# A change to a kernel

A Trainium2 kernel in Tile for eight cores. Each change is traced through the code before it is run; then its result is given, and at the end why.

## The inputs

From the reference program:

~~~python
D_MODEL = 1024
BATCH = 1
SEQ = 512
DEPTH = 1
N_META = 16
BLOCK = 128
PAD = BLOCK - N_META
CHUNK = 64
HG_HEADS = D_MODEL // 128
HG_DK = 128
HG_DV = 128
HG_KDIM = HG_HEADS * HG_DK
HG_WIDTH = HG_HEADS * HG_DV
DA_HEADS = D_MODEL // 128
DA_D = 64
DA_WIDTH = DA_HEADS * 2 * DA_D
ROPE_DIM = DA_D // 4
ROPE_THETA = 500000.0
EPS = 1e-6
PROJ_SIZES = (HG_KDIM, HG_KDIM, HG_WIDTH, HG_WIDTH,
              DA_WIDTH, DA_WIDTH, DA_WIDTH, DA_WIDTH, D_MODEL, D_MODEL)
PROJ_WIDTH = sum(PROJ_SIZES)
kernel_name = "hgrn2_diffattn_gated_hybrid"
_drawn_inputs = setup_float32
def setup_float32(seed: int = 0) -> dict:
    key = jax.random.key(0)
    ks = jax.random.split(key, 14)
    f32 = jnp.float32
    nrm = lambda k, shape, s: jax.random.normal(k, shape, f32) * s
    return {
        "x": nrm(ks[0], (BATCH, SEQ, D_MODEL), 1.0),
        "meta_tokens": nrm(ks[1], (N_META, D_MODEL), 1.0),
        "norm_g": 1.0 + nrm(ks[2], (DEPTH, D_MODEL), 0.02),
        "w_in": nrm(ks[3], (DEPTH, D_MODEL, PROJ_WIDTH), D_MODEL ** -0.5),
        "hg_lb_logits": nrm(ks[4], (DEPTH + 1, HG_KDIM), 0.5),
        "hg_norm_g": 1.0 + nrm(ks[5], (DEPTH, HG_DV), 0.02),
        "da_lambda": nrm(ks[6], (DEPTH, 4, DA_D), 0.1),
        "da_norm_g": 1.0 + nrm(ks[7], (DEPTH, 2 * DA_D), 0.02),
        "w_branch_a": nrm(ks[8], (DEPTH, HG_WIDTH, D_MODEL), HG_WIDTH ** -0.5),
        "w_branch_b": nrm(ks[9], (DEPTH, DA_WIDTH, D_MODEL), DA_WIDTH ** -0.5),
        "w_out": nrm(ks[10], (DEPTH, D_MODEL, D_MODEL), D_MODEL ** -0.5),
        "final_g": 1.0 + nrm(ks[11], (D_MODEL,), 0.02),
    }
def setup_float32(seed=0):
    import zlib
    import numpy as np
    out = dict(_drawn_inputs(seed))
    spreads = {}
    factors = {'norm_g': 3.44, 'hg_norm_g': 8.0, 'da_norm_g': 8.0, 'final_g': 2.827}
    for name, (base, spread) in spreads.items():
        noise = np.random.default_rng([zlib.crc32(name.encode()), seed]).standard_normal(out[name].shape)
        drawn = base * np.exp(spread * noise) if base else spread * noise
        out[name] = __import__('jax').numpy.asarray(drawn.astype(out[name].dtype))
    for name, factor in factors.items():
        out[name] = (out[name] * factor).astype(out[name].dtype)
    return out
def setup_inputs():
    return {k: jnp.asarray(v).astype(jnp.bfloat16) for k, v in setup_float32(0).items()}
~~~

## The kernel

This version passes the check below. Lines that stand in the diff are not repeated here, as marked.

~~~python
import math
import numpy as np
import ml_dtypes
import concourse.bass as bass
from concourse import mybir
F32 = mybir.dt.float32
BF = mybir.dt.bfloat16
ALU = mybir.AluOpType
ACT = mybir.ActivationFunctionType
AX = mybir.AxisListType
D = 1024
EPS = 1e-6
LAM_INIT = 0.8 - 0.6 * math.exp(-0.3 * 0)
GROUPS = [list(range(8))]
LV = 6
def input_shard_spec():
    return {}
def _constants():
    r = np.arange(128)
    neg = np.where(r[None, :] <= r[:, None], 0.0, -1e30).astype(np.float32)
    swap = np.zeros((128, 128), np.float32)
    half = 8
    inv = 500000.0 ** (-np.arange(half, dtype=np.float32) * 2.0 / 16)
    pos = np.arange(528, dtype=np.float32)
    ang = pos[:, None] * inv[None, :].astype(np.float32)
    cos, sin = np.cos(ang), np.sin(ang)
    c = np.ones((128, 528), np.float32)
    s = np.zeros((128, 528), np.float32)
    for b in (0, 64):
        for j in range(half):
            a, e = b + j, b + half + j
            c[a] = cos[:, j]
            c[e] = cos[:, j]
            s[a] = sin[:, j]
            s[e] = -sin[:, j]
            swap[e, a] = 1.0
            swap[a, e] = 1.0
    lm = np.zeros((128, LV, 32), np.float32)
    sp = (r % 32)[:, None]
    tt = np.arange(32)[None, :]
    lm[:, 0] = sp == tt
    for i, h in enumerate((1, 2, 4, 8, 16)):
        lm[:, i + 1] = (sp // (2 * h) == tt // (2 * h)) & ((sp // h) % 2 == 0) & ((tt // h) % 2 == 1)
    c1 = np.concatenate([neg, swap, lm.reshape(128, -1)], 1)
    c2 = np.concatenate([c, s], 1)
    return c1.astype(ml_dtypes.bfloat16), c2.astype(ml_dtypes.bfloat16)
def kernel(tc, ins, outs):
    nc = tc.nc
    x, meta, w_in = ins["x"], ins["meta_tokens"], ins["w_in"]
    out = outs[0]
    c1n, c2n = _constants()
    c1d = nc.inline_tensor(c1n, name="cst_a")
    c2d = nc.inline_tensor(c2n, name="cst_b")
    with (
        tc.sbuf_pool(name="sb", bufs=1) as sb,
        tc.sbuf_pool(name="rot", bufs=2) as rot,
        tc.psum_pool(name="pj", bufs=2) as pjp,
        tc.psum_pool(name="sp", bufs=2) as spp,
        tc.psum_pool(name="op", bufs=2) as opp,
        tc.psum_pool(name="wk", bufs=2) as wkp,
    ):
        def pj():
            return pjp.tile([128, 512], F32, name="pj", tag="pj")
        def wk(shape=(128, 512), dt=F32):
            return wkp.tile(list(shape), dt, name="wk", tag="wk")
        def sp(shape=(128, 512), dt=F32):
            return spp.tile(list(shape), dt, name="sp", tag="sp")
# ... lines 68 to 79 stand in the diff
                                pattern=[[-1, 128]], channel_multiplier=1)
        ident = ident[:]
        mhalf = sb.tile([128, 8], F32, name="mhalf")
        nc.gpsimd.memset(mhalf[:], -0.5)
# ... lines 84 to 97 stand in the diff
        nc.gpsimd.dma_start(out=sm2[3:4, :], in_=ins["da_norm_g"][:, :])
        lamr = sb.tile([128, 256], BF, name="lamr")
        nc.gpsimd.dma_start(
            out=lamr[:], in_=ins["da_lambda"][0].rearrange("a b -> (a b)").unsqueeze(0).to_broadcast([128, 256]))
        load_w("hq")
        load_w("ak")
        c1 = sb.tile([128, 256 + LV * 32], BF, name="c1")
        c2 = sb.tile([128, 1056], BF, name="c2")
        nc.sync.dma_start(out=c2[:], in_=c2d[:, :])
        nc.sync.dma_start(out=c1[:], in_=c1d[:, :])
# ... lines 108 to 114 stand in the diff
        cosT, sinT = c2[:, 0:528], c2[:, 528:1056]
        wA = sb.tile([128, 8, D], BF, name="wA")
        wB = sb.tile([128, 8, D], BF, name="wB")
        wO = sb.tile([128, 8, D], BF, name="wO")
        for t, n in ((wA, "w_branch_a"), (wB, "w_branch_b"), (wO, "w_out")):
            v = ins[n][0].rearrange("(k p) c -> p k c", p=128)
            for q in range(4):
                nc.sync.dma_start(out=t[:, 2 * q:2 * q + 2, :], in_=v[:, 2 * q:2 * q + 2, :])
        xr = sb.tile([64, D], BF, name="xr")
        nc.sync.dma_start(out=xr[:], in_=x[0, bass.ds(pid * 64, 64), :])
        fgr = sb.tile([128, 512], BF, name="fgr")
        for hf_ in range(2):
            nc.sync.dma_start(out=fgr[64 * hf_:64 * hf_ + 64, :],
                              in_=ins["final_g"][512 * hf_:512 * hf_ + 512].unsqueeze(0).to_broadcast([64, 512]))
        warm = sb.tile([128, 1], F32, name="warm")
        nc.scalar.activation(warm[:], mhalf[:, 0:1], ACT.Exp)
        wz = sb.tile([128, 512], BF, name="wz")
# ... lines 132 to 142 stand in the diff
        dgr = sb.tile([128, 5, 128], F32, name="dgr")
# ... lines 144 to 182 stand in the diff
            for k in range(8):
                nc.tensor.matmul(ps[:], wt[n][:, k, :], uT[:, k, :], start=k == 0, stop=k == 7)
                if with_meta:
# ... lines 186 to 197 stand in the diff
        nc.vector.tensor_copy(cols[:, 8:12], pst2[:])
        lbt = sb.tile([128, 4], F32, name="lbt")
        nc.vector.tensor_sub(lbt[:, 0:1], cols[:, 8:9], cols[:, 9:10])
        nc.scalar.activation(lbt[:, 0:1], lbt[:, 0:1], ACT.Tanh, scale=0.5)
        fa, fb, fnb = lbt[:, 1:2], lbt[:, 2:3], lbt[:, 3:4]
        nc.vector.tensor_scalar(fa, lbt[:, 0:1], 0.25, 0.75, ALU.mult, ALU.add)
        nc.vector.tensor_scalar(fb, lbt[:, 0:1], -0.25, 0.25, ALU.mult, ALU.add)
        nc.vector.tensor_scalar(fnb, lbt[:, 0:1], 0.25, -0.25, ALU.mult, ALU.add)
        ps, pm = proj("hf", True)
        th = sb.tile([128, 528], F32, name="th")
        nc.vector.tensor_mul(th[:, 0:16], pm[:], rb[:, 0:16])
        nc.vector.tensor_mul(th[:, 16:528], ps[:], rbs)
        nc.scalar.activation(th[:], th[:], ACT.Tanh, scale=0.5)
        F = {1: sb.tile([128, 528], F32, name="F1")}
        K = {1: sb.tile([128, 528], BF, name="K1")}
        nc.vector.tensor_scalar(F[1][:], th[:], fb, fa, ALU.mult, ALU.add)
        nc.scalar.activation(K[1][:], th[:], ACT.Identity, scale=fnb, bias=fb)
        ps, _ = proj("hq")
        qd = sb.tile([128, 512], BF, name="qd")
        nc.vector.tensor_mul(qd[:], ps[:], rbs)
        Q = {1: sb.tile([128, 512], BF, name="Q1")}
        nc.vector.tensor_mul(Q[1][:], qd[:], F[1][:, 16:528])
        cosr = sb.tile([128, 528], F32, name="cosr")
        sinr = sb.tile([128, 528], F32, name="sinr")
        nc.gpsimd.tensor_mul(cosr[:], rb[:], cosT)
        nc.gpsimd.tensor_mul(sinr[:], rb[:], sinT)
        qk = {}
        kTm = sb.tile([128, 32], BF, name="kTm")
        nc.gpsimd.memset(kTm[:], 0.0)
        for n, scl in (("ak", 1.0), ("aq", 0.125)):
            ps, pm = proj(n, n == "ak")
            w = 528 if n == "ak" else 512
            m0 = w - 512
            a = sb.tile([128, w], BF, name=f"ra_{n}")
            b = sb.tile([128, w], BF, name=f"rb_{n}")
            nc.vector.tensor_mul(b[:, m0:], ps[:], sinr[:, 16:528])
            nc.vector.tensor_mul(a[:, m0:], ps[:], cosr[:, 16:528])
            r = sb.tile([128, w], BF, name=f"rot_{n}")
            psw = wk()
            nc.tensor.matmul(psw[:], swap, b[:, m0:], start=True, stop=False)
            nc.tensor.matmul(psw[:], ident, a[:, m0:], start=False, stop=True)
            nc.scalar.mul(r[:, m0:], psw[:], scl)
            if pm is not None:
                nc.vector.tensor_mul(b[:, 0:16], pm[:], sinr[:, 0:16])
                nc.vector.tensor_mul(a[:, 0:16], pm[:], cosr[:, 0:16])
                psw2 = op([128, 16])
                nc.tensor.matmul(psw2[:], swap, b[:, 0:16], start=True, stop=False)
                nc.tensor.matmul(psw2[:], ident, a[:, 0:16], start=False, stop=True)
                nc.scalar.copy(r[:, 0:16], psw2[:])
            if pm is not None:
                for hh in range(2):
                    pr = slice(64 * hh, 64 * hh + 64)
                    nc.scalar.copy(kTm[pr, 16 * hh:16 * hh + 16], psw2[pr, :])
            qk[n] = r
        qT, kT = qk["aq"], qk["ak"]
        V = sb.tile([128, 5, 256], BF, name="V")
        for rb_ in (0, 2):
            pv = pj()
            for b in range(2):
                for k in range(8):
                    nc.tensor.matmul(pv[:, 256 * b:256 * b + 256], uT[:, k, 128 * (rb_ + b):128 * (rb_ + b) + 128],
                                     wvv[:, k, :], start=k == 0, stop=k == 7)
            for b in range(2):
                nc.scalar.mul(V[:, rb_ + b + 1, :], pv[:, 256 * b:256 * b + 256], rs[:, rb_ + b:rb_ + b + 1])
        pv = wk()
        for k in range(8):
# ... lines 264 to 270 stand in the diff
        Km = sb.tile([128, 4, 32], BF, name="Km")
        nc.gpsimd.memset(Km[:, :, 0:16], 0.0)
        P = [[sb.tile([128, 128 + 128 * (i + 1)], BF, name=f"P{i}{h}") for h in range(2)] for i in range(4)]
        for i in range(4):
            for h in range(2):
                nc.gpsimd.memset(P[i][h][:, 0:128].rearrange("p (a t) -> p a t", a=4)[:, :, 0:16], 0.0)
        h = 1
        while h < 256:
            nb = F[h].shape[1]
            if h >= 16:
                nb = 512 // h
            off = F[h].shape[1] - nb
            Fh = F[h][:, off:].rearrange("p (b two) -> p b two", two=2)
            F[2 * h] = sb.tile([128, nb // 2], F32, name=f"F{2 * h}")
            (nc.vector if h == 1 else nc.gpsimd).tensor_mul(F[2 * h][:], Fh[:, :, 0], Fh[:, :, 1])
            ko = 0 if h < 16 else (16 if K[h].shape[1] == 528 else 0)
            kv = K[h][:, ko:].rearrange("p (b two h) -> p b two h", two=2, h=h)
            nkb = kv.shape[1]
            K[2 * h] = sb.tile([128, nkb * 2 * h], BF, name=f"K{2 * h}")
            kn = K[2 * h][:].rearrange("p (b two h) -> p b two h", two=2, h=h)
            nc.gpsimd.tensor_mul(kn[:, :, 0, :], kv[:, :, 0, :], Fh[:, :, 1].unsqueeze(2).to_broadcast([128, nkb, h]))
            nc.scalar.copy(kn[:, :, 1, :], kv[:, :, 1, :])
            so = (nb - 512 // h) // 2
            qv = Q[h][:].rearrange("p (b two h) -> p b two h", two=2, h=h)
            Q[2 * h] = sb.tile([128, 512], BF, name=f"Q{2 * h}")
# ... lines 296 to 302 stand in the diff
        Q512 = sb.tile([128, 256], BF, name="Q512")
        nc.vector.tensor_scalar(Q512[:], Q[256][:, 256:512], F[256][:, 0:1], None, ALU.mult)
        gcol = sb.tile([128, 2], F32, name="gcol")
        nc.vector.tensor_scalar(gcol[:, 0:1], cols[:, 10:11], 0.5, None, ALU.mult)
        nc.vector.tensor_scalar(gcol[:, 1:2], cols[:, 11:12], 0.5 * (1.0 - LAM_INIT), None, ALU.mult)
        lamp = sb.tile([128, 2, 64], F32, name="lamp")
        lams = sb.tile([128, 4], F32, name="lams")
        nlam = lams[:, 3:4]
        lr = lamr[:].rearrange("p (a b c) -> p a b c", a=2, b=2)
        nc.vector.tensor_mul(lamp[:], lr[:, :, 0, :], lr[:, :, 1, :])
        nc.vector.tensor_reduce(lams[:, 0:2], lamp[:], axis=AX.X, op=ALU.add)
        nc.scalar.activation(lams[:, 0:2], lams[:, 0:2], ACT.Exp)
        nc.vector.tensor_sub(lams[:, 2:3], lams[:, 1:2], lams[:, 0:1])
        nc.vector.tensor_scalar(lams[:, 3:4], lams[:, 2:3], -LAM_INIT, None, ALU.add)
        sg = sb.tile([128, 8, 2, 64], BF, name="sg")
        sgr = sb.tile([128, 8, 2, 64], BF, name="sgr")
        snd = [sb.tile([128, 8, 64], BF, name=f"snd{n}") for n in "AB"]
        rcv = [sb.tile([128, 8, 64], BF, name=f"rcv{n}") for n in "AB"]
        fo = sb.tile([128, 512], BF, name="fo")
        fin = sb.tile([128, 8, 512], BF, name="fin")
        nm = sb.tile([128, 8, 2], F32, name="nm")
        ls = sb.tile([128, 8, 2], F32, name="ls")
        nc.gpsimd.memset(ls[:], 0.0)
        dg = sb.tile([128, 8, 128], BF, name="dg")
# ... lines 327 to 416 stand in the diff
        pa, pb = sp(), sp()
        lev = [(qd[:], ks(1)), (Q[1][:], ks(1)), (Q[2][:], ks(2)), (Q[4][:], ks(4)), (Q[8][:], ks(8)),
               (Q[16][:], ks(16))]
        for l, (qq, kk) in enumerate(lev):
            for c in range(4):
                for a in range(4):
                    j = 4 * c + a
                    dst = pa if l < 4 else pb
                    o = (l % 4) * 128 + c * 32
                    nc.tensor.matmul(dst[32 * a:32 * a + 32, o:o + 32], kk[:, 32 * j:32 * j + 32],
                                     qq[:, 32 * j:32 * j + 32], start=True, stop=True,
                                     tile_position=(0, 32 * a))
        for c in range(4):
            for a in (0, 2):
                j = 4 * c + a
                nc.tensor.matmul(pb[32 * a:32 * a + 32, 256 + c * 32:288 + c * 32], ks(32)[:, 32 * j:32 * j + 32],
                                 Q[32][:, 32 * j + 32:32 * j + 64], start=True, stop=True,
                                 tile_position=(0, 32 * a))
        ma = sb.tile([128, 4, 4, 32], BF, name="ma")
        mb = sb.tile([128, 2, 4, 32], BF, name="mb")
        for dst, src, l0, nl in ((ma, pa, 0, 4), (mb, pb, 4, 2)):
            nc.vector.tensor_mul(dst[:], src[:, 0:128 * nl].rearrange("p (l c t) -> p l c t", l=nl, c=4),
                                 lmask[:, l0:l0 + nl, :].unsqueeze(2).to_broadcast([128, nl, 4, 32]))
        nc.vector.tensor_add(ma[:, 0:2], ma[:, 0:2], ma[:, 2:4])
        nc.vector.tensor_add(ma[:, 0:2], ma[:, 0:2], mb[:])
        ATd = AT[:].rearrange("p s (t e) -> p (s t) e", e=32)
        for a in range(4):
            pr = slice(32 * a, 32 * a + 32)
            dview = ATd[pr, a::20, :]
            nc.vector.tensor_add(dview, ma[pr, 0], ma[pr, 1])
            if a in (0, 2):
                nc.scalar.copy(ATd[pr, a + 1::20, :], pb[pr, 256:384].rearrange("p (c t) -> p c t", c=4))
        p1, p2, p3 = wk(), wk(), sp()
        nc.tensor.matmul(p1[:, 0:128], ks(128)[:, 0:128], Q[128][:, 128:256], start=True, stop=True)
        nc.tensor.matmul(p1[:, 128:384], K[256][:, 0:128], Q[256][:, 256:512], start=True, stop=True)
        nc.tensor.matmul(p1[:, 384:512], ks(128)[:, 256:384], Q[128][:, 384:512], start=True, stop=True)
        nc.tensor.matmul(p2[:, 0:256], K[256][:, 128:256], Q[256][:, 256:512], start=True, stop=True)
        for c in range(4):
            nc.tensor.matmul(p2[0:64, 256 + 64 * c:320 + 64 * c], ks(64)[:, 128 * c:128 * c + 64],
                             Q[64][:, 128 * c + 64:128 * c + 128], start=True, stop=True)
        nc.tensor.matmul(p3[:, 0:256], Kmb, Q[256][:, 0:256], start=True, stop=True)
        nc.tensor.matmul(p3[:, 256:512], Kmb, Q512[:], start=True, stop=True)
        nc.scalar.copy(AT[:, 0, 128:512], p1[:, 0:384])
        nc.scalar.copy(AT[:, 2, 384:512], p1[:, 384:512])
        nc.scalar.copy(AT[:, 1, 256:512], p2[:, 0:256])
        for c in range(4):
            nc.vector.tensor_copy(AT[0:64, c, 128 * c + 64:128 * c + 128], p2[0:64, 256 + 64 * c:320 + 64 * c])
        ATm = sb.tile([128, 512], BF, name="ATm")
        nc.scalar.copy(ATm[:], p3[:])
        oA = op()
        for i in range(4):
            o = oA[:, 128 * i:128 * i + 128]
# ... lines 469 to 481 stand in the diff
            nc.vector.tensor_mul(zr[:], ps[:], rbs)
            t = rot.tile([128, 512], BF, name="tg", tag="tz")
            nc.scalar.activation(t[:], zr[:], ACT.Tanh, scale=0.5)
            nc.vector.tensor_scalar(sg[:, :, ab, :], t[:].rearrange("p (s f) -> p s f", s=8), 0.5, 0.5, ALU.mult,
                                    ALU.add)
        pair = sb.tile([128, 128], F32, name="pair")
        for a in range(2):
            for b in range(2):
                nc.gpsimd.tensor_copy(pair[64 * a:64 * a + 64, 64 * b:64 * b + 64],
                                      ident[64 * a:64 * a + 64, 64 * a:64 * a + 64])
        m_ = sb.tile([128, 8, 64], BF, name="m")
        mA = sb.tile([128, 8, 64], BF, name="mA")
        mB = sb.tile([128, 8, 64], BF, name="mB")
        def branch(ab, half, dst):
            w = (wA, wB)[ab]
            y = wk([128, 4, 64])
            for d in range(4):
                for k in range(8):
                    c = 128 * (4 * half + d)
                    nc.tensor.matmul(y[:, d, :], w[:, k, c:c + 128], rcv[ab][:, k, :], start=k == 0, stop=k == 7)
            hs = slice(4 * half, 4 * half + 4)
            nc.vector.tensor_mul(dst[:, hs, :], y[:], sgr[:, hs, ab, :])
        with tc.collective(replica_groups=GROUPS, shared_outs=[rcv[0][:], rcv[1][:], sgr[:], fin[:]], sems=4) as cc:
            def swap_rows(dst, src, i):
                inc = cc.remote_dma_broadcast_einops(dst, src, remote_sem=cc.sems[i], rearrange="R p S f -> S p R f")
                cc.wait_inc(cc.sems[i], inc, acquire=[dst])
            swap_rows(rcv[0][:], snd[0][:], 0)
            swap_rows(sgr[:].rearrange("p r a f -> p r (a f)"), sg[:].rearrange("p r a f -> p r (a f)"), 1)
            swap_rows(rcv[1][:], snd[1][:], 2)
            for half in range(2):
                branch(0, half, mA)
            for half in range(2):
                branch(1, half, mB)
                hs = slice(4 * half, 4 * half + 4)
                nc.vector.tensor_add(m_[:, hs, :], mA[:, hs, :], mB[:, hs, :])
            po = wk()
            for k in range(-1, 8):
                for hh in range(2):
                    pr = slice(64 * hh, 64 * hh + 64)
                    cs = slice(512 * hh, 512 * hh + 512)
# ... lines 522 to 528 stand in the diff
            nc.vector.tensor_scalar(fs[:, 1:2], pf[:, 0:1], EPS, None, ALU.add)
            nc.gpsimd.tensor_tensor(out=fs[:, 1:2], in0=fs[:, 1:2], in1=mhalf[:, 0:1], op=ALU.pow)
            nc.vector.scalar_tensor_tensor(fo[:], po[:], fs[:, 1:2], fgr[:], ALU.mult, ALU.mult)
            inc = cc.remote_dma_broadcast_einops(fin[:], fo[:], remote_sem=cc.sems[3], repeat="R p f -> S p R f")
            cc.wait_inc(cc.sems[3], inc, acquire=[fin[:]])
        for hh in range(2):
            eng = nc.sync if hh == 0 else nc.scalar
            eng.dma_start(out=out[0, :, 512 * hh:512 * hh + 512].rearrange("(r p) f -> p r f", p=64),
                          in_=fin[64 * hh:64 * hh + 64, :, :])
~~~

## The check

Each version is built for the chip and then run in the instruction-level simulator with its race detector on. The run must end, and the outputs must be finite and agree with the reference within bounds. A version can fail by a data race, a semaphore race, a deadlock, NaN or inf, wrong values, a read of memory that it has not written, or a refusal by the build. The simulator fills memory that was never written with NaN and refuses most reads of bytes that still belong to an earlier tile. Tile gives a tile its slot at its first write; tiles of one tag take their slots in the order in which the code first writes them, while other ready work may be reordered; a deadlock over slots is found when the kernel is built.

## Change 1, to the kernel above

~~~diff
--- before.py
+++ after.py
@@ -68,12 +68,12 @@
         def op(shape=(128, 512), dt=F32):
             return opp.tile(list(shape), dt, name="op", tag="op")
         xs = [sb.tile([128, D], BF, name=f"x{j}") for j in range(4)]
-        mt = sb.tile([128, D], BF, name="mt")
-        nc.vector.memset(mt[:], 0.0)
+        mt = sb.tile([16, D], BF, name="mt")
         for j in range(4):
             nc.sync.dma_start(out=xs[j][:], in_=x[0, 128 * j:128 * (j + 1), :])
+        nc.scalar.dma_start(out=mt[:], in_=meta[:, :])
         sm = sb.tile([8, 128], BF, name="sm")
-        nc.scalar.dma_start(out=sm[:], in_=ins["norm_g"][0, :].rearrange("(k p) -> k p", p=128))
+        nc.gpsimd.dma_start(out=sm[:], in_=ins["norm_g"][0, :].rearrange("(k p) -> k p", p=128))
         ident = sb.tile([128, 128], BF, name="ident")
         nc.gpsimd.memset(ident[:], 0.0)
         nc.gpsimd.affine_select(out=ident[:], in_=ident[:], compare_op=ALU.not_equal, fill=1.0, base=0,
@@ -84,14 +84,14 @@
         pid = nc.sync.partition_id()
         wv = w_in[0].rearrange("(k p) c -> p k c", p=128)
         sec = dict(hq=0, hf=1, hi=2, hz=3, aq=4, ak=5, av=6, az=7, ga=8, gb=9)
-        wt = {n: sb.tile([128, 8, 128], BF, name=f"w_{n}") for n in sec if n not in ("hi", "av")}
+        wt = {n: sb.tile([128, 8, 128], BF, name=f"w_{n}") for n in sec if n not in ("hi", "av", "hz", "az")}
         wvv = sb.tile([128, 8, 256], BF, name="w_v")
+        wzz = sb.tile([128, 8, 256], BF, name="w_z")
         wt["hi"], wt["av"] = wvv[:, :, 0:128], wvv[:, :, 128:256]
+        wt["hz"], wt["az"] = wzz[:, :, 0:128], wzz[:, :, 128:256]
         def load_w(n):
             nc.sync.dma_start(out=wt[n][:, :, :], in_=wv[:, :, bass.ds(pid * 128 + sec[n] * 1024, 128)])
         load_w("hf")
-        for a in range(4):
-            nc.gpsimd.dma_start(out=mt[32 * a + 16:32 * a + 32, :], in_=meta[:, :])
         sm2 = sb.tile([4, 128], BF, name="sm2")
         nc.sync.dma_start(out=sm2[0:2, :], in_=ins["hg_lb_logits"][:, bass.ds(pid * 128, 128)])
         nc.gpsimd.dma_start(out=sm2[2:3, :], in_=ins["hg_norm_g"][:, :])
@@ -108,7 +108,7 @@
         load_w("aq")
         load_w("hi")
         load_w("av")
-        for n in ("hz", "ga", "gb", "az"):
+        for n in ("hz", "az", "ga", "gb"):
             load_w(n)
         neg, swap = c1[:, 0:128], c1[:, 128:256]
         lmask = c1[:, 256:].rearrange("p (l t) -> p l t", l=LV)
@@ -132,11 +132,14 @@
         nc.vector.memset(wz[:], 0.0)
         ones = sb.tile([128, 128], F32, name="ones")
         nc.vector.memset(ones[:], 1.0)
-        pwm = op()
-        for _ in range(5):
-            nc.tensor.matmul(pwm[:], wz[:, 0:128], wz[:], start=True, stop=True)
+        pwm = pj()
+        def keep_warm(n):
+            for _ in range(n):
+                nc.tensor.matmul(pwm[:], wz[:, 0:128], wz[:], start=True, stop=True)
+        keep_warm(4)
         uT = sb.tile([128, 8, 512], BF, name="uT")
         uTm = sb.tile([128, 8, 32], BF, name="uTm")
+        nc.gpsimd.memset(uTm[:, :, 0:16], 0.0)
         cols = sb.tile([128, 12], F32, name="cols")
         ss = sb.tile([128, 10], F32, name="ss")
         rs = sb.tile([128, 5], F32, name="rs")
@@ -144,39 +147,52 @@
         pst = op([128, 8], BF)
         nc.tensor.transpose(pst[:], sm[:], ident[0:8, 0:8])
         nc.vector.tensor_copy(cols[:, 0:8], pst[:])
-        NA = 512
-        NV = 5
-        def tpose(j):
+        def tpose(j, nv):
             pt = (wk, sp)[j % 2]([128, 8, 128], BF)
             for k in range(8):
                 nc.tensor.transpose(pt[:, k, :], xs[j][:, 128 * k:128 * k + 128], ident)
             c = slice(128 * j, 128 * j + 128)
-            nc.vector.tensor_mul(uT[:, 0:NV, c], pt[:, 0:NV, :],
-                                 cols[:, 0:NV].unsqueeze(2).to_broadcast([128, NV, 128]))
-            for k in range(NV, 8):
+            nc.vector.tensor_mul(uT[:, 0:nv, c], pt[:, 0:nv, :],
+                                 cols[:, 0:nv].unsqueeze(2).to_broadcast([128, nv, 128]))
+            for k in range(nv, 8):
                 nc.scalar.activation(uT[:, k, c], pt[:, k, :], ACT.Copy, scale=cols[:, k:k + 1])
-        def stats(src, j):
-            junk = rot.tile([128, 512], BF, name="jk1", tag="jk1")
-            junk2 = rot.tile([128, 512], BF, name="jk2", tag="jk2")
-            s0, s1 = ss[:, 2 * j:2 * j + 1], ss[:, 2 * j + 1:2 * j + 2]
-            nc.scalar.activation(junk[:], src[:, 0:NA], ACT.Square, scale=1.0 / 32, accum_out=s0)
-            nc.vector.tensor_tensor_reduce(junk2[:], src[:, NA:], src[:, NA:], 1.0 / D, EPS, ALU.mult, ALU.add, s1)
-        def rstd(j):
-            s0, s1 = ss[:, 2 * j:2 * j + 1], ss[:, 2 * j + 1:2 * j + 2]
-            nc.gpsimd.tensor_add(s0, s0, s1)
-            nc.gpsimd.tensor_tensor(out=rs[:, j:j + 1], in0=s0, in1=mhalf[:, 0:1], op=ALU.pow)
-            nc.vector.tensor_scalar(dgr[:, j, :], ident, rs[:, j:j + 1], None, ALU.mult)
-        for j in range(4):
-            tpose(j)
-        pt = op([128, 8, 32], BF)
-        for k in range(8):
-            nc.tensor.transpose(pt[:, k, :], mt[0:32, 128 * k:128 * k + 128], ident[0:32, 0:32])
-        nc.vector.tensor_mul(uTm[:], pt[:], cols[:, 0:8].unsqueeze(2).to_broadcast([128, 8, 32]))
-        for j in range(4):
-            stats(xs[j], j)
-            rstd(j)
-        stats(mt, 4)
-        rstd(4)
+        def stats(src, j, on_act):
+            n = src.shape[0]
+            junk = sb.tile([n, D], BF, name=f"jk{j}")
+            s0 = ss[0:n, j:j + 1]
+            if on_act:
+                nc.scalar.activation(junk[:], src[:], ACT.Square, scale=1.0 / 32, accum_out=s0)
+                nc.gpsimd.tensor_scalar(s0, s0, EPS, None, ALU.add)
+            else:
+                nc.vector.tensor_tensor_reduce(junk[:], src[:], src[:], 1.0 / D, EPS, ALU.mult, ALU.add, s0)
+            nc.gpsimd.tensor_tensor(out=rs[0:n, j:j + 1], in0=s0, in1=mhalf[0:n, 0:1], op=ALU.pow)
+        with tc.manual_schedule(engines={mybir.EngineType.Activation, mybir.EngineType.DVE, mybir.EngineType.PE}):
+            stats(xs[0], 0, True)
+            tpose(0, 8)
+            keep_warm(1)
+            stats(mt, 4, True)
+            tpose(1, 6)
+            keep_warm(1)
+            pt = op([128, 8, 16], BF)
+            for k in range(8):
+                nc.tensor.transpose(pt[:, k, :], mt[:, 128 * k:128 * k + 128], ident[0:16, 0:16])
+            stats(xs[1], 1, True)
+            tpose(2, 6)
+            keep_warm(1)
+            tpose(3, 6)
+            keep_warm(3)
+            stats(xs[2], 2, True)
+            nc.vector.tensor_mul(uTm[:, :, 16:32], pt[:], cols[:, 0:8].unsqueeze(2).to_broadcast([128, 8, 16]))
+            stats(xs[3], 3, False)
+            nc.vector.tensor_scalar(dgr[0:16, 4, 0:16], ident[0:16, 0:16], rs[0:16, 4:5], None, ALU.mult)
+            for j in range(4):
+                nc.vector.tensor_scalar(dgr[:, j, :], ident, rs[:, j:j + 1], None, ALU.mult)
+        rsh = sb.tile([128, 4], F32, name="rsh")
+        nc.gpsimd.tensor_scalar(rsh[:], rs[:, 0:4], 0.5, None, ALU.mult)
+        rep = sb.tile([16, 4, 32], F32, name="rep")
+        nc.gpsimd.memset(rep[:], 0.0)
+        nc.gpsimd.tensor_copy(rep[:, :, 16:32], ident[0:16, 0:16].unsqueeze(1).to_broadcast([16, 4, 16]))
+        rmeta = sb.tile([128, 1], F32, name="rmeta")
         def proj(n, with_meta=False):
             ps = pj()
             pm = op([128, 16]) if with_meta else None
@@ -186,12 +202,14 @@
                     nc.tensor.matmul(pm[:], wt[n][:, k, :], uTm[:, k, 16:32], start=k == 0, stop=k == 7)
             return ps, pm
         rb = sb.tile([128, 528], F32, name="rb")
-        prb, prm = sp(), op([128, 32])
+        prb, prm = sp(), wk([128, 17])
         for j in range(4):
             nc.tensor.matmul(prb[:, 128 * j:128 * j + 128], ones[:], dgr[:, j, :], start=True, stop=True)
-        nc.tensor.matmul(prm[:], ones[0:32, :], dgr[0:32, 4, 0:32], start=True, stop=True)
+        nc.tensor.matmul(prm[:, 0:16], ones[0:16, :], dgr[0:16, 4, 0:16], start=True, stop=True)
+        nc.tensor.matmul(prm[:, 16:17], rep[:].rearrange("p a t -> p (a t)"), rs[0:16, 4:5], start=True, stop=True)
+        nc.scalar.copy(rb[:, 0:16], prm[:, 0:16])
+        nc.scalar.copy(rmeta[:], prm[:, 16:17])
         nc.scalar.copy(rb[:, 16:528], prb[:])
-        nc.scalar.copy(rb[:, 0:16], prm[:, 16:32])
         rbs = rb[:, 16:528]
         pst2 = op([128, 4], BF)
         nc.tensor.transpose(pst2[:], sm2[:], ident[0:4, 0:4])
@@ -264,7 +282,7 @@
             a = k % 4
             nc.tensor.matmul(pv[32 * a:32 * a + 32, 0:256], uTm[:, k, :], wvv[:, k, :], start=k < 4, stop=k >= 4,
                              tile_position=(0, 32 * a))
-        nc.scalar.mul(V[:, 0, :], pv[:, 0:256], rs[:, 4:5])
+        nc.scalar.mul(V[:, 0, :], pv[:, 0:256], rmeta[:])
         AT = sb.tile([128, 4, 512], BF, name="AT")
         for c in range(4):
             nc.gpsimd.memset(AT[:, c, 128 * c:128 * c + 128], 0.0)
@@ -296,7 +314,7 @@
             qn = Q[2 * h][:].rearrange("p (b two h) -> p b two h", two=2, h=h)
             nc.vector.tensor_mul(qn[:, :, 1, :], qv[:, :, 1, :],
                                  Fh[:, so:, 0].unsqueeze(2).to_broadcast([128, 256 // h, h]))
-            nc.scalar.copy(qn[:, :, 0, :], qv[:, :, 0, :])
+            nc.vector.tensor_copy(qn[:, :, 0, :], qv[:, :, 0, :])
             h *= 2
         nc.gpsimd.tensor_copy(Km[:, :, 16:32], K[16][:, 0:16].unsqueeze(1).to_broadcast([128, 4, 16]))
         Kmb = Km[:].rearrange("p a t -> p (a t)")
@@ -327,90 +345,30 @@
         ob = sb.tile([128, 2, 512], BF, name="ob")
         stt = sb.tile([128, 2, 4], F32, name="stt")
         dd = sb.tile([128, 2, 4, 128], BF, name="dd")
-        rsqd = 128.0 ** -0.5
-        def head_norm(o, br, i):
+        zz = sb.tile([128, 4, 256], BF, name="zz")
+        for rb_ in (0, 2):
+            pz = pj()
+            tz = rot.tile([128, 2, 256], BF, name="tz", tag="tz")
+            for b in range(2):
+                t_ = slice(128 * (rb_ + b), 128 * (rb_ + b) + 128)
+                for k in range(8):
+                    nc.tensor.matmul(pz[:, 256 * b:256 * b + 256], uT[:, k, t_], wzz[:, k, :], start=k == 0,
+                                     stop=k == 7)
+                nc.scalar.activation(tz[:, b, :], pz[:, 256 * b:256 * b + 256], ACT.Tanh,
+                                     scale=rsh[:, rb_ + b:rb_ + b + 1])
+            nc.vector.scalar_tensor_tensor(zz[:, rb_:rb_ + 2, :], tz[:], 1.0,
+                                           pz[:].rearrange("p (b c) -> p b c", b=2), ALU.add, ALU.mult)
+        def finish(o, T, br, i):
             junk = rot.tile([128, 128], BF, name="junk", tag="junk")
             q_ = slice(128 * i, 128 * i + 128)
             st = stt[:, br, i:i + 1]
-            nc.scalar.activation(junk[:], o, ACT.Square, scale=rsqd, accum_out=st)
-            nc.vector.tensor_copy(ob[:, br, q_], o)
+            nc.scalar.activation(junk[:], o, ACT.Square, scale=128.0 ** -0.5, accum_out=st)
             nc.gpsimd.tensor_scalar(st, st, EPS, None, ALU.add)
             nc.gpsimd.tensor_tensor(out=st, in0=st, in1=mhalf[:, 0:1], op=ALU.pow)
-            nc.vector.tensor_scalar(dd[:, br, i, :], ident, st, None, ALU.mult)
-        def gate(T, br, z, i0, n):
-            sl = slice(128 * i0, 128 * (i0 + n))
-            nc.vector.scalar_tensor_tensor(snd[br][:, 2 * i0:2 * (i0 + n), :].rearrange("p s f -> p (s f)"), T,
-                                           gcol[:, br:br + 1], z[:, sl], ALU.mult, ALU.mult)
-        def silu_part(n, name):
-            ps, _ = proj(n)
-            zr = rot.tile([128, 512], F32, name="zr", tag="zr")
-            nc.vector.tensor_mul(zr[:], ps[:], rbs)
-            t = rot.tile([128, 512], BF, name="tz", tag="tz")
-            nc.scalar.activation(t[:], zr[:], ACT.Tanh, scale=0.5)
-            z = sb.tile([128, 512], BF, name=name)
-            nc.vector.scalar_tensor_tensor(z[:], t[:], 1.0, zr[:], ALU.add, ALU.mult)
-            return z
-        zB = silu_part("az", "zB")
-        def attn_block(i):
-            nk = 128 * (i + 1)
-            q_ = slice(128 * i, 128 * i + 128)
-            off = 0 if i == 3 else 16
-            Ss = [sp(), sp()]
-            o = op([128, 4, 128])
-            mc = [o[:, 3, 16 * h:16 * h + 16] if i == 3 else Ss[h][:, 0:16] for h in range(2)]
-            if i == 3:
-                nc.tensor.matmul(o[:, 3, 0:32], qT[:, q_], kTm[:], start=True, stop=True)
-            else:
-                for h in range(2):
-                    hp = slice(64 * h, 64 * h + 64)
-                    nc.tensor.matmul(mc[h], qT[hp, q_], kT[hp, 0:16], start=True, stop=True)
-            for h in range(2):
-                hp = slice(64 * h, 64 * h + 64)
-                nc.tensor.matmul(Ss[h][:, off:off + nk], qT[hp, q_], kT[hp, 16:16 + nk], start=True, stop=False)
-            for h in range(2):
-                nc.tensor.matmul(Ss[h][:, off + nk - 128:off + nk], ident, neg, start=False, stop=True)
-            for h in range(2):
-                S, mcols = Ss[h], mc[h]
-                idx = 2 * i + h
-                if i < 3:
-                    nc.vector.tensor_reduce(nm[:, idx, 0:1], S[:, 0:nk + 16], axis=AX.X, op=ALU.max, negate=True)
-                    nc.scalar.activation(P[i][h][:, 112:128 + nk], S[:, 0:nk + 16], ACT.Exp, bias=nm[:, idx, 0:1],
-                                         accum_out=ls[:, idx, 0:1])
-                else:
-                    nc.vector.tensor_reduce(nm[:, idx, 1:2], mcols, axis=AX.X, op=ALU.max, negate=True)
-                    nc.vector.tensor_reduce(nm[:, idx, 0:1], S[:], axis=AX.X, op=ALU.max, negate=True)
-                    nc.vector.tensor_tensor(nm[:, idx, 0:1], nm[:, idx, 0:1], nm[:, idx, 1:2], op=ALU.min)
-                    nc.scalar.activation(P[i][h][:, 112:128], mcols, ACT.Exp, bias=nm[:, idx, 0:1],
-                                         accum_out=ls[:, idx, 1:2])
-                    nc.scalar.activation(P[i][h][:, 128:640], S[:], ACT.Exp, bias=nm[:, idx, 0:1],
-                                         accum_out=ls[:, idx, 0:1])
-                    nc.vector.tensor_add(ls[:, idx, 0:1], ls[:, idx, 0:1], ls[:, idx, 1:2])
-                pm_ = P[i][h][:, 0:128].rearrange("p (a t) -> p a t", a=4)
-                nc.gpsimd.tensor_copy(pm_[:, 0:3, 16:32], pm_[:, 3:4, 16:32].to_broadcast([128, 3, 16]))
-                nc.vector.reciprocal(ls[:, idx, 0:1], ls[:, idx, 0:1])
-                if h == 0:
-                    nc.vector.tensor_scalar(dg[:, idx, :], ident, ls[:, idx, 0:1], None, ALU.mult)
-                else:
-                    nc.vector.tensor_scalar(dg[:, idx, :], ident, ls[:, idx, 0:1], nlam, ALU.mult, ALU.mult)
-            PTs = sb.tile([128, 128 * (i + 2)], BF, name=f"PT{i}")
-            pt = wk()
-            for b in range(i + 1, -1, -1):
-                tgt = pt[:, 128 * b:128 * b + 128] if b < 4 else o[:, 2, :]
-                for h in range(2):
-                    l_ = P[i][h][:, 128 * b:128 * b + 128]
-                    nc.tensor.matmul(tgt, l_, dg[:, 2 * i + h, :], start=h == 0, stop=h == 1)
-            nb = min(4, i + 2)
-            nc.scalar.copy(PTs[:, 0:128 * nb], pt[:, 0:128 * nb])
-            if i == 3:
-                nc.vector.tensor_copy(PTs[:, 512:640], o[:, 2, :])
-            for b in range(i + 2):
-                nc.tensor.matmul(o[:, 0, :], PTs[:, 128 * b:128 * b + 128], V[:, b, 128:256], start=b == 0,
-                                 stop=b == i + 1)
-            head_norm(o[:, 0, :], 1, i)
-            nc.tensor.matmul(o[:, 1, :], ob[:, 1, q_], dd[:, 1, i, :], start=True, stop=True)
-            return o
-        for i in (3, 2, 1, 0):
-            gate(attn_block(i)[:, 1, :], 1, zB, i, 1)
+            nc.vector.tensor_mul(ob[:, br, q_], o, zz[:, i, 128 * br:128 * br + 128])
+            nc.vector.tensor_scalar(dd[:, br, i, :], ident, st, rs[:, i:i + 1], ALU.mult, ALU.mult)
+            nc.tensor.matmul(T, ob[:, br, q_], dd[:, br, i, :], start=True, stop=True)
+            nc.scalar.mul(snd[br][:, 2 * i:2 * i + 2, :].rearrange("p s f -> p (s f)"), T, gcol[:, br:br + 1])
         def ks(hh):
             t = K[hh]
             return t[:, t.shape[1] - 512:]
@@ -469,13 +427,68 @@
             nc.tensor.matmul(o, ATm[:, 128 * i:128 * i + 128], V[:, 0, 0:128], start=True, stop=False)
             for s in range(i + 1):
                 nc.tensor.matmul(o, AT[:, s, 128 * i:128 * i + 128], V[:, s + 1, 0:128], start=False, stop=s == i)
-        zA = silu_part("hz", "zA")
-        TA = op()
+        TA = wk()
         for i in range(4):
             q_ = slice(128 * i, 128 * i + 128)
-            head_norm(oA[:, q_], 0, i)
-            nc.tensor.matmul(TA[:, q_], ob[:, 0, q_], dd[:, 0, i, :], start=True, stop=True)
-        gate(TA[:], 0, zA, 0, 4)
+            finish(oA[:, q_], TA[:, q_], 0, i)
+        def attn_block(i):
+            nk = 128 * (i + 1)
+            q_ = slice(128 * i, 128 * i + 128)
+            off = 0 if i == 3 else 16
+            Ss = [sp(), sp()]
+            o = op([128, 4, 128])
+            mc = [o[:, 3, 16 * h:16 * h + 16] if i == 3 else Ss[h][:, 0:16] for h in range(2)]
+            if i == 3:
+                nc.tensor.matmul(o[:, 3, 0:32], qT[:, q_], kTm[:], start=True, stop=True)
+            else:
+                for h in range(2):
+                    hp = slice(64 * h, 64 * h + 64)
+                    nc.tensor.matmul(mc[h], qT[hp, q_], kT[hp, 0:16], start=True, stop=True)
+            for h in range(2):
+                hp = slice(64 * h, 64 * h + 64)
+                nc.tensor.matmul(Ss[h][:, off:off + nk], qT[hp, q_], kT[hp, 16:16 + nk], start=True, stop=False)
+            for h in range(2):
+                nc.tensor.matmul(Ss[h][:, off + nk - 128:off + nk], ident, neg, start=False, stop=True)
+            for h in range(2):
+                S, mcols = Ss[h], mc[h]
+                idx = 2 * i + h
+                if i < 3:
+                    nc.vector.tensor_reduce(nm[:, idx, 0:1], S[:, 0:nk + 16], axis=AX.X, op=ALU.max, negate=True)
+                    nc.scalar.activation(P[i][h][:, 112:128 + nk], S[:, 0:nk + 16], ACT.Exp, bias=nm[:, idx, 0:1],
+                                         accum_out=ls[:, idx, 0:1])
+                else:
+                    nc.vector.tensor_reduce(nm[:, idx, 1:2], mcols, axis=AX.X, op=ALU.max, negate=True)
+                    nc.vector.tensor_reduce(nm[:, idx, 0:1], S[:], axis=AX.X, op=ALU.max, negate=True)
+                    nc.vector.tensor_tensor(nm[:, idx, 0:1], nm[:, idx, 0:1], nm[:, idx, 1:2], op=ALU.min)
+                    nc.scalar.activation(P[i][h][:, 112:128], mcols, ACT.Exp, bias=nm[:, idx, 0:1],
+                                         accum_out=ls[:, idx, 1:2])
+                    nc.scalar.activation(P[i][h][:, 128:640], S[:], ACT.Exp, bias=nm[:, idx, 0:1],
+                                         accum_out=ls[:, idx, 0:1])
+                    nc.vector.tensor_add(ls[:, idx, 0:1], ls[:, idx, 0:1], ls[:, idx, 1:2])
+                pm_ = P[i][h][:, 0:128].rearrange("p (a t) -> p a t", a=4)
+                nc.gpsimd.tensor_copy(pm_[:, 0:3, 16:32], pm_[:, 3:4, 16:32].to_broadcast([128, 3, 16]))
+                nc.vector.reciprocal(ls[:, idx, 0:1], ls[:, idx, 0:1])
+                if h == 0:
+                    nc.vector.tensor_scalar(dg[:, idx, :], ident, ls[:, idx, 0:1], None, ALU.mult)
+                else:
+                    nc.vector.tensor_scalar(dg[:, idx, :], ident, ls[:, idx, 0:1], nlam, ALU.mult, ALU.mult)
+            PTs = sb.tile([128, 128 * (i + 2)], BF, name=f"PT{i}")
+            pt = wk()
+            for b in range(i + 1, -1, -1):
+                tgt = pt[:, 128 * b:128 * b + 128] if b < 4 else o[:, 2, :]
+                for h in range(2):
+                    l_ = P[i][h][:, 128 * b:128 * b + 128]
+                    nc.tensor.matmul(tgt, l_, dg[:, 2 * i + h, :], start=h == 0, stop=h == 1)
+            nb = min(4, i + 2)
+            nc.scalar.copy(PTs[:, 0:128 * nb], pt[:, 0:128 * nb])
+            if i == 3:
+                nc.vector.tensor_copy(PTs[:, 512:640], o[:, 2, :])
+            for b in range(i + 2):
+                nc.tensor.matmul(o[:, 0, :], PTs[:, 128 * b:128 * b + 128], V[:, b, 128:256], start=b == 0,
+                                 stop=b == i + 1)
+            finish(o[:, 0, :], o[:, 1, :], 1, i)
+        for i in (3, 2, 1, 0):
+            attn_block(i)
         for ab, n in enumerate(("ga", "gb")):
             ps, _ = proj(n)
             zr = rot.tile([128, 512], F32, name="zr", tag="zr")
@@ -522,7 +535,7 @@
                     l_, r_ = (ident[0:64, 0:64], xr[:, cs]) if k < 0 else (m_[:, k, :], wO[:, k, cs])
                     nc.tensor.matmul(po[pr, :], l_, r_, start=k < 0, stop=k == 7, tile_position=(0, 64 * hh))
             fs = sb.tile([128, 2], F32, name="fs")
-            junk = rot.tile([128, 512], BF, name="jk3", tag="jk1")
+            junk = rot.tile([128, 512], BF, name="jk3", tag="tz")
             nc.scalar.activation(junk[:], po[:], ACT.Square, scale=1.0 / 32, accum_out=fs[:, 0:1])
             pf = wk([128, 2])
             nc.tensor.matmul(pf[:, 0:1], pair[:], fs[:, 0:1], start=True, stop=True)
~~~

### Trace

**Step 1. Hunks.**
1. `mt` shrinks to [16, D], loaded on the scalar queue; `sm` moves to the gpsimd queue.
2. `hz`, `az` become halves of `wzz`; the four partial `mt` loads go.
3. Load order: `az` before `ga`.
4. `pwm` moves from tag `op` to `pj`; `uTm[:, :, 0:16]` gets a memset.
5. Statistics and transposes rewritten inside `manual_schedule`; new `jk0..4`, `rsh`, `rep`, `rmeta`.
6. `prm` becomes `wk([128, 17])` with two matmuls.
7. `V[:, 0, :]` is scaled by `rmeta`.
8. The even-half `Q` copy moves to DVE.
9. `silu_part`, `head_norm`, `gate` give way to `zz` and `finish`.
10. Attention moves behind the HGRN part; `TA` moves to `wk`.
11. `jk3` takes tag `tz`.

**Step 2. Is every part of the meta path written before it is read?** `mt` is filled whole by `nc.scalar.dma_start(out=mt[:], in_=meta[:, :])`, 16 rows of 1024. Each of eight transposes takes [16, 128] with `ident[0:16, 0:16]` into `pt[:, k, :]`, [128, 16] bf16: even, aligned runs, so each element lands at its own address. DVE writes `uTm[:, :, 16:32]` from them, and gpsimd writes `uTm[:, :, 0:16]`. All 32 columns exist for the V matmul, and `proj` reads only 16:32. No unwritten byte.

**Step 3. Statistics with 16 rows.** For j = 4, n = 16: `s0 = ss[0:16, 4:5]`, and `rs[0:16, 4:5]` is the only written part of column 4. Who reads rows 16 to 127? `dgr[0:16, 4, 0:16]` uses `rs[0:16, 4:5]`; the `rep` matmul uses `rs[0:16, 4:5]`; `rsh` uses `rs[:, 0:4]`; `finish` uses `rs[:, i:i + 1]`, i ≤ 3. The one whole-column reader, the old `V[:, 0]` scale, is replaced. Values: ACT squares x/32, so the sum is Σx²/1024, and gpsimd adds EPS; the DVE path has factor 1/D and initial value EPS. Equal, then the power -0.5.

**Step 4. `prm` and `rmeta`.** `prm[:, 0:16]` = ones[16,128]ᵀ by the 16×16 diagonal, giving rs of the meta tokens on each partition. `prm[:, 16:17]` has lhsT `rep` [16, 128] and rhs [16, 1]. Column 32a+16+t of `rep` is unit vector t, so `rmeta[32a+16+t] = rs[t,4]` and the other rows are 0. The second start=True shares the bank with the finished first group. The Trainium skill's PSUM page says `first_mm` clears bits and keeps data, so columns 0:16 stay. In V, rows 32a to 32a+15 are zero because `uTm[:, :, 0:16]` is zero; zero times zero is finite.

**Step 5. Can the manual order lock up?** PE order: tpose 0, warm, tpose 1, warm, the mt transposes, tpose 2, warm, tpose 3, three warm matmuls. Tiles: tpose 0 and 2 take the two `wk` slots, 1 and 3 the two `sp` slots, and `pst` and `pt` the two `op` slots, so no release is needed inside the block. `pwm` occupies one `pj` slot until its last matmul; `hf` uses the other and `hq` follows the release. ACT: Square x0, Square mt, two copies of tpose 1, Square x1, copies of 2 and 3, Square x2. DVE: products 0 to 3, uTm, stats of x3, then the `dgr` products. DVE waits on PE, DMA or gpsimd (`rs`), gpsimd on ACT or earlier DVE work, ACT on PE, DMA or earlier DVE work. No edge points back: for `dgr[:, 3, :]` the x3 reduction precedes it on DVE itself.

**Step 6. Bank sharing.** In tpose 1, DVE reads `pt[:, 0:6, :]` and ACT `pt[:, 6:8, :]` of one bank. Even two reads collide by the PSUM page, but two engines on one bank of a tile receive a dependency from Tile, and the program order DVE then ACT agrees with both fixed queues. `prm` later takes a `wk` slot after tpose 0's readers. Pools remain 4 × 2 = 8 banks.

**Step 7. `zz`.** First trip rb_ = 0: b = 0 writes `pz[:, 0:256]` over tokens 0:128, b = 1 `pz[:, 256:512]` over 128:256; the last trip covers 256:512. `start` at b = 1 comes after group b = 0 has stopped, so nothing is overwritten. Tanh takes scale rs/2, an SBUF [128, 1] operand. The DVE instruction has one PSUM input, `pz`, and `tz` from SBUF. Result: (1 + tanh(rs·p/2))·p. Is a factor rs missing against silu?

**Step 8. It returns in `finish`.** `dd` = ident × st × `rs[:, i:i + 1]`, two fp32 pointer scalars. T[c, t] = o·zz·st·rs, and `gcol` carries 0.5: exactly 0.5·z·(1+tanh(z/2)) times the norm and gain. Columns: br 0 reads `zz[:, i, 0:128]`, which is `hz`; br 1 the `az` half. `snd[br][:, 2i:2i+2, :]` is [128, 128], covering slots 0 to 7 over four trips. `T` in `o[:, 1, :]` clears bits when `o[:, 0, :]` is complete, and it depends on `ob`, hence on the read of `o`.

**Step 9. Slot order after the move.** `oA` is one `op` tile, `TA` one `wk` tile after `p1`, `p2`. Trip i of `finish` frees nothing early, but the four trips need no further tile of those tags. Attention i = 3 takes the second `op` slot, two `sp` slots after `pa`, `pb`, `p3` are drained, and one `wk`. i = 2 takes the `op` slot of `oA`, whose readers precede. i = 0 reuses in the same pattern. No tile waits for a later one. `jk3` in `tz` has 1024 bytes, as do the other tiles of that tag.

**Step 10. Space.** The five `jk` tiles add 10240 bytes and `zz` 2048; jk1, jk2 (4096) and zA, zB (2048) go. Sum, padded to 32: inputs to `mhalf` 10784; projections 20480; to `c2` 3776; branch weights 49152; to `ones` 4640; to `dgr` 11424; `jk` 10240; to `rmeta` 576; to `rot_*` 20000; V, AT, Km, P 14080; F, K, Q ladders 18720; to `lams` 1088; sg to `dg` 19584; ob to `zz` 6176; ma, mb, ATm 2560; PT 3584; pair to `fs` 3616; rot 6656. Total 207136 against about 212,800. It fits by about 5,700 bytes.

**Step 11. Remaining.** The DVE copy of `qv[:, :, 0, :]` and the DVE product write disjoint halves of `Q[2h]`. Gpsimd's new operands (`rs`, `rsh`, `ident`, `rep`, `uTm`) are all SBUF. The gate loop still uses `zr` and `tz`, both defined.

**Step 12. Forecast.** No fault was followed to a failure. The riskiest new access is the partly written column `rs[:, 4]`, closed by `rs[0:16, 4:5]` in both readers and `rmeta[:]` in the V scale. The residual doubt lies in how the builder treats `manual_schedule`. A pass is expected.

Verdict before the run: it passes the check (chance of passing: 83 in 100).

### Result

The version passed the check.

## Why change 1 passed

A near version read memory that it had not written, or went out of bounds:

~~~text
concourse.bass_interp.WorkerFailure: Worker process crashed during simulation: 1 (exit code 1), 2 (exit code 1), 3 (exit code 1), 4 (exit code 1), 5 (exit code 1), 6 (exit code 1), 7 (exit code 1), 8 (exit code 1)
Worker 1 raised ValueError: mt_116: access pattern [[32768, 4], [1, 16384]] at element offset 16384, with 2-byte elements, spans bytes [0, 32768) of each partition, counted from the tensor's first byte there, but the tensor's bytes there are [0, 2048). On trn2 a run past the end does not wrap into the next partition: it lands on whatever is allocated after the tensor in the same one. Keep the access inside the tensor, or allocate one tensor that covers the whole range
[cut]
~~~

From that version to this one (the hunks that bear on the fault; 3 others are left out):

~~~diff
--- before.py
+++ after.py
@@ -69,10 +69,8 @@
             return opp.tile(list(shape), dt, name="op", tag="op")
         xs = [sb.tile([128, D], BF, name=f"x{j}") for j in range(4)]
-        mt = sb.tile([128, D], BF, name="mt")
-        nc.vector.memset(mt[:], 0.0)
+        mt = sb.tile([16, D], BF, name="mt")
         for j in range(4):
             nc.sync.dma_start(out=xs[j][:], in_=x[0, 128 * j:128 * (j + 1), :])
-        nc.scalar.dma_start(out=mt[:].rearrange("(a p) d -> a p d", a=4)[:, 16:32, :],
-                            in_=meta[:, :].unsqueeze(0).to_broadcast([4, 16, D]))
+        nc.scalar.dma_start(out=mt[:], in_=meta[:, :])
         sm = sb.tile([8, 128], BF, name="sm")
         nc.gpsimd.dma_start(out=sm[:], in_=ins["norm_g"][0, :].rearrange("(k p) -> k p", p=128))
@@ -142,4 +140,5 @@
         uT = sb.tile([128, 8, 512], BF, name="uT")
         uTm = sb.tile([128, 8, 32], BF, name="uTm")
+        nc.gpsimd.memset(uTm[:, :, 0:16], 0.0)
         cols = sb.tile([128, 12], F32, name="cols")
         ss = sb.tile([128, 10], F32, name="ss")
@@ -183,10 +183,15 @@
             keep_warm(3)
             stats(xs[2], 2, True)
-            nc.vector.tensor_mul(uTm[:], pt[:], cols[:, 0:8].unsqueeze(2).to_broadcast([128, 8, 32]))
+            nc.vector.tensor_mul(uTm[:, :, 16:32], pt[:], cols[:, 0:8].unsqueeze(2).to_broadcast([128, 8, 16]))
             stats(xs[3], 3, False)
-            for j in (0, 4, 1, 2, 3):
+            nc.vector.tensor_scalar(dgr[0:16, 4, 0:16], ident[0:16, 0:16], rs[0:16, 4:5], None, ALU.mult)
+            for j in range(4):
                 nc.vector.tensor_scalar(dgr[:, j, :], ident, rs[:, j:j + 1], None, ALU.mult)
-        rsh = sb.tile([128, 5], F32, name="rsh")
-        nc.gpsimd.tensor_scalar(rsh[:], rs[:], 0.5, None, ALU.mult)
+        rsh = sb.tile([128, 4], F32, name="rsh")
+        nc.gpsimd.tensor_scalar(rsh[:], rs[:, 0:4], 0.5, None, ALU.mult)
+        rep = sb.tile([16, 4, 32], F32, name="rep")
+        nc.gpsimd.memset(rep[:], 0.0)
+        nc.gpsimd.tensor_copy(rep[:, :, 16:32], ident[0:16, 0:16].unsqueeze(1).to_broadcast([16, 4, 16]))
+        rmeta = sb.tile([128, 1], F32, name="rmeta")
         def proj(n, with_meta=False):
             ps = pj()
@@ -198,9 +203,11 @@
             return ps, pm
         rb = sb.tile([128, 528], F32, name="rb")
-        prb, prm = sp(), wk([128, 32])
+        prb, prm = sp(), wk([128, 17])
         for j in range(4):
             nc.tensor.matmul(prb[:, 128 * j:128 * j + 128], ones[:], dgr[:, j, :], start=True, stop=True)
-        nc.tensor.matmul(prm[:], ones[0:32, :], dgr[0:32, 4, 0:32], start=True, stop=True)
-        nc.scalar.copy(rb[:, 0:16], prm[:, 16:32])
+        nc.tensor.matmul(prm[:, 0:16], ones[0:16, :], dgr[0:16, 4, 0:16], start=True, stop=True)
+        nc.tensor.matmul(prm[:, 16:17], rep[:].rearrange("p a t -> p (a t)"), rs[0:16, 4:5], start=True, stop=True)
+        nc.scalar.copy(rb[:, 0:16], prm[:, 0:16])
+        nc.scalar.copy(rmeta[:], prm[:, 16:17])
         nc.scalar.copy(rb[:, 16:528], prb[:])
         rbs = rb[:, 16:528]
@@ -276,5 +283,5 @@
             nc.tensor.matmul(pv[32 * a:32 * a + 32, 0:256], uTm[:, k, :], wvv[:, k, :], start=k < 4, stop=k >= 4,
                              tile_position=(0, 32 * a))
-        nc.scalar.mul(V[:, 0, :], pv[:, 0:256], rs[:, 4:5])
+        nc.scalar.mul(V[:, 0, :], pv[:, 0:256], rmeta[:])
         AT = sb.tile([128, 4, 512], BF, name="AT")
         for c in range(4):
~~~

The riskiest place is the four-group meta layout. `pv` keeps a separate partial sum in each 32-partition group, so the token scale is needed at partitions 32a+16 to 32a+31 for a = 0 to 3.

The near version copied the meta rows into the four blocks with one DMA, so that their statistics would land on those partitions: `mt[:].rearrange("(a p) d -> a p d", a=4)[:, 16:32, :]`. Its pattern `[[32768, 4], [1, 16384]]` steps 32 rows of 1024 elements in dim 0, then runs 16384 elements on along the same partition. That is 32768 bytes against a row of 2048, and the message refuses it. The SBUF and DMA pages of the Trainium skill state the deciding rule, and the message agrees: partitions come from dim 0 alone, and a longer run does not wrap into the next partition.

Here `nc.scalar.dma_start(out=mt[:], in_=meta[:, :])` fills a [16, D] tile, one partition per row. The scale is replicated on TensorE instead: column 32a+16+t of `rep` is unit vector t, so `rep` against `rs[0:16, 4:5]` puts the scale of token t at partition 32a+16+t and 0 elsewhere. `nc.gpsimd.memset(uTm[:, :, 0:16], 0.0)` keeps the other 16 columns written, `rmeta[:]` replaces the 128-row read of `rs[:, 4:5]` in the V scale, and the `dgr` product for the meta tokens is narrowed to `rs[0:16, 4:5]`. The earlier passing kernel was safe because it issued four DMAs, one per block `mt[32 * a + 16:32 * a + 32, :]`. No chip run is shown.

The trace in hindsight. No step's conclusion proved false here. Step 3 miscounts in one place: it calls the old V scale the one whole-column reader, but in the kernel before, `rstd(4)` also read `rs[:, 4:5]` on all 128 rows for `dgr[:, 4, :]`; the change narrows that product to 16 rows, as the same step's list shows. Step 2 closed the place where the near version broke: `mt` is filled whole, 16 rows of 1024, with no partition step in a later dim. The step did not state that dim-0 rule. Steps 3 and 4 closed the rest: only `rs[0:16, 4:5]` is read of column 4, and `rmeta` is defined on all 128 partitions. The sum in step 10 recounts to 207136 bytes, about 5,700 under about 212,800. Step 12 left `manual_schedule` open as unknown builder behaviour; the pass shows that the build accepted this order and the run ended.

To carry over. When a change replicates rows into partition blocks, check that the on-chip DMA view steps partitions in dim 0 only. If the replication moves to a matmul, check that each formerly 128-row reader gets an operand written on all its partitions.
